# A change to a kernel

A Trainium2 kernel in Tile. Each change is traced through the code before it is run; then its result is given, and at the end why.

## The inputs

From the reference program:

~~~python
D_MODEL = 1024
BATCH = 1
SEQ = 1024
DEPTH = 1
CHUNK = 64
Q_BLOCK = 128
A_HEADS = 8
A_HEAD_DIM = D_MODEL // 16
A_WIDTH = A_HEADS * A_HEAD_DIM
POOL_WINDOWS = (2, 4, 8, 16)
POOL_GROUPS = len(POOL_WINDOWS)
POOL_WIDTH = D_MODEL // 4
POOL_GROUP_DIM = POOL_WIDTH // POOL_GROUPS
CONV_WIDTH = D_MODEL // 4
CONV_K = 3
N_BRANCH = 3
MIX_WIDTH = A_WIDTH + POOL_WIDTH + CONV_WIDTH
D_FF = 4 * D_MODEL
RMS_EPS = 1e-6
NEG_INF = -1e30
IN_COLS = 3 * A_WIDTH + A_HEADS + POOL_WIDTH + 3 * CONV_WIDTH + N_BRANCH * D_MODEL
kernel_name = 'hybrid_fox_pool_conv_block'
_drawn_inputs = setup_inputs
def setup_inputs(seed: int = 0) -> dict:
    key = jax.random.key(seed)
    ks = jax.random.split(key, 20)
    def nrm(k, shape, std):
        return jax.random.normal(k, shape, jnp.float32) * std
    d = D_MODEL
    branch_row_scale = jnp.concatenate([
        jnp.full((A_WIDTH,), A_WIDTH ** -0.5, jnp.float32),
        jnp.full((POOL_WIDTH,), POOL_WIDTH ** -0.5, jnp.float32),
        jnp.full((CONV_WIDTH,), CONV_WIDTH ** -0.5, jnp.float32)])
    return {
        'x': nrm(ks[0], (BATCH, SEQ, d), 1.0),
        'c': nrm(ks[1], (BATCH, d), 1.0),
        'w_ada': nrm(ks[2], (DEPTH, d, 6 * d), 0.5 * d ** -0.5),
        'b_ada': nrm(ks[3], (DEPTH, 6 * d), 0.02),
        'g_mix_pre': 1.0 + nrm(ks[4], (DEPTH, d), 0.05),
        'g_mix_post': 1.0 + nrm(ks[5], (DEPTH, d), 0.05),
        'g_ff_pre': 1.0 + nrm(ks[6], (DEPTH, d), 0.05),
        'g_ff_post': 1.0 + nrm(ks[7], (DEPTH, d), 0.05),
        'w_in': nrm(ks[8], (DEPTH, d, IN_COLS), d ** -0.5),
        'b_f': 3.0 + nrm(ks[9], (DEPTH, A_HEADS), 0.1),
        'w_pool': nrm(ks[10], (DEPTH, POOL_GROUPS, POOL_GROUP_DIM, POOL_GROUP_DIM), POOL_GROUP_DIM ** -0.5),
        'pool_scale': 1.0 + nrm(ks[11], (DEPTH, POOL_WIDTH), 0.1),
        'conv_w': nrm(ks[12], (DEPTH, CONV_K, CONV_WIDTH), CONV_K ** -0.5),
        'w_branch': nrm(ks[13], (DEPTH, MIX_WIDTH, d), 1.0) * branch_row_scale[None, :, None],
        'w_out': nrm(ks[14], (DEPTH, d, d), d ** -0.5),
        'w_ff1': nrm(ks[15], (DEPTH, d, D_FF), d ** -0.5),
        'w_ff2': nrm(ks[16], (DEPTH, D_FF, d), D_FF ** -0.5),
    }
def setup_inputs(seed=0):
    import zlib
    import numpy as np
    out = dict(_drawn_inputs(seed))
    spreads = {}
    factors = {'g_mix_post': 3.491,
     'g_ff_pre': 3.494,
     'g_ff_post': 4.117,
     'b_f': 64.0,
     'pool_scale': 3.445}
    for name, (base, spread) in spreads.items():
        noise = np.random.default_rng([zlib.crc32(name.encode()), seed]).standard_normal(out[name].shape)
        drawn = base * np.exp(spread * noise) if base else spread * noise
        out[name] = __import__('jax').numpy.asarray(drawn.astype(out[name].dtype))
    for name, factor in factors.items():
        out[name] = (out[name] * factor).astype(out[name].dtype)
    return out
~~~

## The kernel

This version passes the check below.

~~~python
from contextlib import ExitStack
import concourse.bass as bass
import concourse.tile as tile
from concourse import mybir
from concourse.masks import make_identity
from concourse._compat import with_exitstack
F32 = mybir.dt.float32
F32R = mybir.dt.float32r
BF16 = mybir.dt.bfloat16
AF = mybir.ActivationFunctionType
ALU = mybir.AluOpType
P = 128
S = 1024
D = 1024
KT = D // P
NT = S // P
NH = 8
DH = 64
HALF = 512
DFF = 4096
NF = DFF // P
EPS = 1e-6
NEG = -1e30
VA = 4 * DH + NH
VB = 4 * DH
CH = 2
C_BADA, C_GMPRE, C_GMPOST, C_GFPRE, C_GFPOST, C_PS, C_CW = 0, 48, 56, 64, 72, 80, 82
N_COLS = 88
@with_exitstack
def kernel_body(
    ctx: ExitStack,
    tc: tile.TileContext,
    x: bass.AP,
    c: bass.AP,
    w_ada: bass.AP,
    cols: bass.AP,
    b_f: bass.AP,
    w_in: bass.AP,
    w_vf: bass.AP,
    w_pool: bass.AP,
    w_branch: bass.AP,
    w_out: bass.AP,
    w_ff1: bass.AP,
    w_ff2: bass.AP,
    out: bass.AP,
):
    nc = tc.nc
    V, A, G, T = nc.vector, nc.scalar, nc.gpsimd, nc.tensor
    const = ctx.enter_context(tc.tile_pool(name="const", bufs=1))
    small = ctx.enter_context(tc.tile_pool(name="small", bufs=4))
    big = ctx.enter_context(tc.tile_pool(name="big", bufs=1))
    psum = ctx.enter_context(tc.tile_pool(name="psum", bufs=1, space=bass.MemoryType.PSUM))
    dram = ctx.enter_context(tc.tile_pool(name="dram", bufs=1, space=bass.MemoryType.DRAM))
    BUFS = {"H": 16, "B": 16, "M": 8, "raw": 2, "whi": 2, "wlo": 2, "G": 4}
    PBUFS = {"mm": 3, "s": 2, "pt": 2, "av": 1}
    uid = [0]
    def sb(tag, dtype=F32, shape=(P, 1024), name=None):
        uid[0] += 1
        return big.tile(list(shape), dtype, tag=tag, name=f"{name or tag}_{uid[0]}", bufs=BUFS[tag])
    def ps(tag, shape=(P, HALF)):
        uid[0] += 1
        return psum.tile(list(shape), F32, tag=tag, name=f"ps_{tag}_{uid[0]}", bufs=PBUFS[tag])
    def f32(ap):
        return ap.bitcast(F32)
    def split(hi, lo, src):
        A.activation(hi, src, AF.Copy)
        V.tensor_tensor(out=lo, in0=src, in1=f32(hi), op=ALU.subtract)
    def load_w(src):
        raw = sb("raw", name="wr")
        nc.sync.dma_start(raw, src)
        hi = sb("whi", F32R)
        lo = sb("wlo", F32R)
        split(hi, lo, raw)
        return hi, lo
    colt = const.tile([P, N_COLS], F32, name="colt")
    nc.sync.dma_start(colt, cols)
    cb = sb("G", name="cb")
    nc.sync.dma_start(cb, c.broadcast_to([P, D]))
    x_t = [None] * NT
    def load_x(t):
        x_t[t] = sb("B", name="x")
        nc.sync.dma_start(x_t[t], x[t])
    for t in range(4):
        load_x(t)
    ident = const.tile([P, P], F32, name="ident")
    make_identity(nc, ident)
    identb = const.tile([P, P], BF16, name="identb")
    V.tensor_copy(identb, ident)
    maskb = const.tile([P, P], BF16, name="maskb")
    G.memset(maskb, 0.0)
    G.affine_select(out=maskb, in_=maskb, compare_op=ALU.is_ge, fill=NEG, base=0,
                    pattern=[[-1, P]], channel_multiplier=1)
    misc = sb("B", name="misc")
    tri = misc[:, 0:P]
    G.memset(tri, 1.0)
    G.affine_select(out=tri, in_=tri, compare_op=ALU.is_ge, fill=0.0, base=0,
                    pattern=[[1, P]], channel_multiplier=-1)
    ones = misc[:, P:2 * P]
    G.memset(ones, 1.0)
    junk = const.tile([P, D], BF16, name="junk")
    bfb = const.tile([P, NH], F32, name="bfb")
    nc.sync.dma_start(bfb, b_f.broadcast_to([P, NH]))
    modc = const.tile([P, 48], F32, name="modc")
    am = const.tile([P, 8], F32, name="am")
    af = const.tile([P, 8], F32, name="af")
    inv = const.tile([P, 2, 16], F32, name="inv")
    for i in range(16):
        G.memset(inv[:, :, i:i + 1], float(i + 1))
    for g in range(4):
        r0 = (g % 2) * 64
        sl = inv[r0:r0 + 64, g // 2, :]
        V.tensor_scalar(sl, sl, float(2 << g), None, op0=ALU.min)
    V.reciprocal(inv, inv)
    br_d = dram.tile([KT, P, S], F32, name="br_d")
    x2_d = dram.tile([NT, P, D], F32, name="x2_d")
    nck_d = dram.tile([NH, S], F32, name="nck_d")
    gr_d = dram.tile([2, D], F32, name="gr_d")
    sg = sb("G", name="sgc")
    A.activation(sg, cb, AF.Sigmoid)
    V.tensor_tensor(out=cb, in0=cb, in1=sg, op=ALU.mult)
    def ada(i, tag):
        w = sb(tag, name="wa")
        nc.sync.dma_start(w, w_ada[i])
        V.tensor_tensor_reduce(out=junk, in0=w, in1=cb, scale=1.0, scalar=colt[:, C_BADA + i:C_BADA + i + 1],
                               op0=ALU.mult, op1=ALU.add, accum_out=modc[:, i:i + 1])
    def rstd(ssq, r):
        n = ssq.shape[-1]
        v = small.tile([P, n], F32, tag="rv", name="rv")
        u = small.tile([P, n], F32, tag="ru", name="ru")
        V.tensor_scalar(v, ssq, 1.0 / D, EPS, op0=ALU.mult, op1=ALU.add)
        A.activation(u, v, AF.Sqrt)
        V.reciprocal(r, u)
        V.tensor_tensor(out=u, in0=v, in1=r, op=ALU.mult)
        V.tensor_tensor(out=u, in0=u, in1=r, op=ALU.mult)
        V.tensor_scalar(u, u, -0.5, 1.5, op0=ALU.mult, op1=ALU.add)
        V.tensor_tensor(out=r, in0=r, in1=u, op=ALU.mult)
    ssq = const.tile([P, NT], F32, name="ssq")
    rs0 = const.tile([P, NT], F32, name="rs0")
    hT = [[sb("H", F32R, name=f"hT{k}{i}") for i in range(2)] for k in range(KT)]
    wv = [None] * KT
    fl = const.tile([P, NT, NH], F32, name="fl")
    vS = [None] * NT
    def norm_half(hf):
        for t in range(4 * hf, 4 * hf + 4):
            A.activation(junk, x_t[t], AF.Square, accum_out=ssq[:, t:t + 1])
        sl = slice(4 * hf, 4 * hf + 4)
        rstd(ssq[:, sl], rs0[:, sl])
        for t in range(4 * hf, 4 * hf + 4):
            if hf == 0:
                V.tensor_scalar(x_t[t], x_t[t], rs0[:, t:t + 1], None, op0=ALU.mult)
            else:
                G.tensor_scalar(x_t[t], x_t[t], rs0[:, t:t + 1], 0.0, op0=ALU.mult, op1=ALU.add)
    def hT_half(hf, k):
        p = ps("pt")
        for i in range(4):
            T.transpose(p[:, i * P:(i + 1) * P], x_t[4 * hf + i][:, k * P:(k + 1) * P], ident)
        h = sb("G", name="h32", shape=(P, HALF))
        A.activation(h, p, AF.Identity, bias=modc[:, k:k + 1], scale=am[:, k:k + 1])
        cs = slice(hf * HALF, (hf + 1) * HALF)
        split(hT[k][0][:, cs], hT[k][1][:, cs], h)
    def v_chains(hf):
        ts_ = range(4 * hf, 4 * hf + 4)
        tags = {0: ["mm", "mm", "mm", "s"], 1: ["s", "av", "mm", "mm"]}
        for part in range(2):
            c0, n = (0, VA) if part == 0 else (VA, VB)
            for t in ts_:
                p = ps(tags[part][t % 4])
                tk = slice(t * P, (t + 1) * P)
                for k in range(KT):
                    wh, wl = wv[k][:, 0, c0:c0 + n], wv[k][:, 1, c0:c0 + n]
                    hh, hl = hT[k][0][:, tk], hT[k][1][:, tk]
                    T.matmul(p[:, :n], hh, wh, start=(k == 0), stop=False)
                    T.matmul(p[:, :n], hh, wl, start=False, stop=False)
                    T.matmul(p[:, :n], hl, wh, start=False, stop=(k == KT - 1))
                if part == 0:
                    vS[t] = sb("B", F32R, (P, NH, 2, DH), name="vS")
                    V.tensor_tensor(out=fl[:, t, :], in0=p[:, VB:VA], in1=bfb, op=ALU.add)
                hs = slice(4 * part, 4 * part + 4)
                pv = p[:, 0:VB].rearrange("p (h d) -> p h d", h=4)
                A.activation(vS[t][:, hs, 0, :], pv, AF.Copy)
                V.tensor_tensor(out=vS[t][:, hs, 1, :], in0=pv, in1=f32(vS[t][:, hs, 0, :]), op=ALU.subtract)
    norm_half(0)
    for k in range(KT):
        ada(8 + k, "B")
        ada(k, "B")
        V.scalar_tensor_tensor(out=am[:, k:k + 1], in0=modc[:, 8 + k:9 + k], scalar=1.0,
                               in1=colt[:, C_GMPRE + k:C_GMPRE + k + 1], op0=ALU.add, op1=ALU.mult)
        raw = sb("raw", name="wvr", shape=(P, VA + VB))
        nc.sync.dma_start(raw, w_vf[k])
        wv[k] = sb("M", F32R, (P, 2, VA + VB), name="wv")
        split(wv[k][:, 0, :], wv[k][:, 1, :], raw)
        hT_half(0, k)
    for t in range(4, 8):
        load_x(t)
    v_chains(0)
    norm_half(1)
    for k in range(KT):
        hT_half(1, k)
    v_chains(1)
    NFL = NT * NH
    flat = fl.rearrange("p t h -> p (t h)")
    e1, s1, s2, q1, lff, pre_f = (misc[:, 256 + i * NFL:256 + (i + 1) * NFL] for i in range(6))
    ncr = misc[:, 640:640 + P]
    V.tensor_scalar(s1, flat, -1.0, None, op0=ALU.mult)
    V.tensor_tensor(out=s1, in0=s1, in1=flat, op=ALU.min)
    A.activation(e1, s1, AF.Exp)
    V.tensor_scalar(s1, e1, 2.0, None, op0=ALU.add)
    V.reciprocal(s1, s1)
    V.tensor_tensor(out=s1, in0=s1, in1=e1, op=ALU.mult)
    V.tensor_tensor(out=s2, in0=s1, in1=s1, op=ALU.mult)
    V.tensor_scalar(q1, s2, 2.0 / 17, 2.0 / 15, op0=ALU.mult, op1=ALU.add)
    for d in (13, 11, 9, 7, 5, 3, 1):
        V.tensor_tensor(out=q1, in0=q1, in1=s2, op=ALU.mult)
        V.tensor_scalar(q1, q1, 2.0 / d, None, op0=ALU.add)
    V.tensor_tensor(out=q1, in0=q1, in1=s1, op=ALU.mult)
    lf = lff.rearrange("p (t h) -> p t h", h=NH)
    V.tensor_scalar(lff, flat, 0.0, None, op0=ALU.min)
    V.tensor_tensor(out=lff, in0=lff, in1=q1, op=ALU.subtract)
    pre = pre_f.rearrange("p (t h) -> p t h", h=NH)
    V.memset(pre[:, 0, :], 0.0)
    for t in range(1, NT):
        V.tensor_tensor(out=pre[:, t, :], in0=pre[:, t - 1, :], in1=lf[:, t - 1, :], op=ALU.add)
    pc = ps("av")
    T.matmul(pc[:, :NFL], tri, lff, start=True, stop=False)
    T.matmul(pc[:, :NFL], ones, pre_f, start=False, stop=True)
    cum = const.tile([P, NT, NH], F32, name="cum")
    V.tensor_copy(cum.rearrange("p t h -> p (t h)"), pc[:, :NFL])
    pr = ps("pt")
    T.transpose(pr[:NFL, :P], cum.rearrange("p t h -> p (t h)"), ident)
    V.tensor_scalar(ncr[:NFL], pr[:NFL, :P], -1.0, None, op0=ALU.mult)
    nc.sync.dma_start(nck_d.rearrange("h (t k) -> t h k", k=P), ncr[:NFL, :])
    def gemm_T(wts, rhs, ks, hf, tag):
        p = ps(tag)
        cs = slice(hf * HALF, (hf + 1) * HALF)
        wh, wl = wts
        n = len(ks)
        for i, (kw, kr) in enumerate(ks):
            a, b = wh[:, kw * P:(kw + 1) * P], wl[:, kw * P:(kw + 1) * P]
            r0, r1 = rhs[kr][0][:, cs], rhs[kr][1][:, cs]
            T.matmul(p, a, r0, start=(i == 0), stop=False)
            T.matmul(p, a, r1, start=False, stop=False)
            T.matmul(p, b, r0, start=False, stop=(i == n - 1))
        return p
    K8 = [(k, k) for k in range(KT)]
    def proj(m, evac):
        wts = load_w(w_in[m])
        for hf in range(2):
            evac(gemm_T(wts, hT, K8, hf, "mm"), hf, slice(hf * HALF, (hf + 1) * HALF))
    A0, B0 = slice(0, 64), slice(64, 128)
    def qk_pair(p):
        QS = [sb("M", F32R, name="qs") for _ in range(2)]
        KH = [sb("M", F32R, name="kh") for _ in range(2)]
        KL = sb("M", F32R, name="kl")
        def ev_q(pp, hf, cs):
            for h, (own, oth) in enumerate(((A0, B0), (B0, A0))):
                A.activation(QS[h][own, cs], pp[own], AF.Copy, scale=0.125)
                V.scalar_tensor_tensor(out=QS[h][oth, cs], in0=pp[own], scalar=0.125,
                                       in1=f32(QS[h][own, cs]), op0=ALU.mult, op1=ALU.subtract)
        def ev_k(pp, hf, cs):
            for h, (own, oth) in enumerate(((A0, B0), (B0, A0))):
                A.activation(KH[h][own, cs], pp[own], AF.Copy)
                A.activation(KH[h][oth, cs], pp[own], AF.Copy)
                V.tensor_tensor(out=KL[own, cs], in0=pp[own], in1=f32(KH[h][own, cs]), op=ALU.subtract)
        proj(2 * p, ev_q)
        proj(2 * p + 1, ev_k)
        return QS, KH, KL
    def attention(p, QS, KH, KL):
        att = sb("M", name="att")
        for h in range(2):
            hd = 2 * p + h
            own = (A0, B0)[h]
            nck = sb("M", name="nck")
            nc.sync.dma_start(nck, nck_d[hd:hd + 1, :].broadcast_to([P, S]))
            for cq in range(4):
                Pt = []
                for i in (2 * cq, 2 * cq + 1):
                    L = (i + 1) * P
                    pr_ = sb("B", name="prob")
                    if i % 2 == 0:
                        G.memset(pr_[:, L:L + P], 0.0)
                    mx = small.tile([P, 1], F32, tag="mx", name="mx")
                    qs = slice(i * P, (i + 1) * P)
                    npc = (L + HALF - 1) // HALF
                    for pc_ in range(npc):
                        c0 = pc_ * HALF
                        n = min(HALF, L - c0)
                        nn = max(n, 256)
                        s = ps("s")
                        last = pc_ == npc - 1
                        T.matmul(s[:, :nn], QS[h][:, qs], KH[h][:, c0:c0 + nn], start=True, stop=False)
                        T.matmul(s[:, :nn], QS[h][own, qs], KL[own, c0:c0 + nn], start=False, stop=not last)
                        if last:
                            T.matmul(s[:, n - P:n], identb, maskb, start=False, stop=True)
                        V.tensor_tensor_reduce(out=pr_[:, c0:c0 + n], in0=s[:, :n], in1=nck[:, c0:c0 + n],
                                               scale=1.0, scalar=(-3e38 if pc_ == 0 else mx),
                                               op0=ALU.add, op1=ALU.max, accum_out=mx)
                    cq_ = cum[:, i, hd:hd + 1]
                    V.tensor_tensor(out=mx, in0=mx, in1=cq_, op=ALU.add)
                    V.tensor_tensor(out=mx, in0=cq_, in1=mx, op=ALU.subtract)
                    sm = small.tile([P, 1], F32, tag="sm", name="sm")
                    A.activation(pr_[:, :L], pr_[:, :L], AF.Exp, bias=mx, scale=1.0, accum_out=sm)
                    V.reciprocal(sm, sm)
                    G.tensor_scalar(pr_[:, :L], pr_[:, :L], sm, 0.0, op0=ALU.mult, op1=ALU.add)
                    Pt.append(pr_)
                av = ps("av")
                nj = 2 * cq + 2
                for j0 in range(0, nj, 2):
                    pt = ps("pt")
                    for jj in range(2):
                        for qq in range(2):
                            o = jj * 256 + qq * P
                            T.transpose(pt[:, o:o + P], Pt[qq][:, (j0 + jj) * P:(j0 + jj + 1) * P], ident)
                    PT = sb("B", F32R, (P, 2, HALF), name="PT")
                    split(PT[:, 0, :], PT[:, 1, :], pt)
                    for jj in range(2):
                        j = j0 + jj
                        st = vS[j][:, hd, :, :].rearrange("p a d -> p (a d)")
                        for pp in range(2):
                            T.matmul(av[:, :256], st, PT[:, pp, jj * 256:(jj + 1) * 256],
                                     start=(j == 0 and pp == 0), stop=(j == nj - 1 and pp == 1))
                tmp = small.tile([64, 256], F32, tag="t256", name="avt", bufs=1)
                A.activation(tmp, av[B0, :256], AF.Copy)
                V.tensor_tensor(out=att[own, cq * 256:(cq + 1) * 256], in0=av[A0, :256], in1=tmp, op=ALU.add)
        nc.sync.dma_start(br_d[p], att)
    def pool_unit(m):
        u, sA, sB = sb("G", name="pu"), sb("G", name="psa"), sb("G", name="psb")
        def ev(pp, hf, cs):
            A.activation(u[:, cs], pp, AF.Copy)
        proj(8 + m, ev)
        src, cur = u, sA
        sums = {}
        for g in range(2 * m + 2):
            w = 1 << g
            V.tensor_copy(cur[:, 0:w], src[:, 0:w])
            V.tensor_tensor(out=cur[:, w:], in0=src[:, w:], in1=src[:, :S - w], op=ALU.add)
            sums[g] = cur
            src, cur = cur, (sB if cur is sA else sA)
        pm = sums[2 * m]
        for r in range(2):
            g = 2 * m + r
            rows = slice(r * 64, r * 64 + 64)
            sm_, o_ = sums[g][rows], pm[rows]
            V.tensor_tensor(out=o_[:, 0:16], in0=sm_[:, 0:16], in1=inv[rows, m, :], op=ALU.mult)
            V.tensor_tensor(out=o_[:, 0:16], in0=o_[:, 0:16], in1=u[rows, 0:16], op=ALU.subtract)
            V.scalar_tensor_tensor(out=o_[:, 16:], in0=sm_[:, 16:], scalar=1.0 / (2 << g),
                                   in1=u[rows, 16:], op0=ALU.mult, op1=ALU.subtract)
        wp = sb("raw", name="wp", shape=(P, DH))
        nc.sync.dma_start(wp, w_pool[2 * m:2 * m + 2].rearrange("g c d -> (g c) d"))
        wpb = sb("whi", name="wpb", shape=(P, P))
        G.memset(wpb, 0.0)
        for r in range(2):
            rows = slice(r * 64, r * 64 + 64)
            V.tensor_copy(wpb[rows, rows], wp[rows, :])
        o = sb("G", name="po")
        for hf in range(2):
            cs = slice(hf * HALF, (hf + 1) * HALF)
            pp = ps("mm")
            T.matmul(pp, wpb, pm[:, cs], start=True, stop=True)
            A.activation(o[:, cs], pp, AF.Copy, scale=colt[:, C_PS + m:C_PS + m + 1])
        nc.sync.dma_start(br_d[4 + m], o)
    def conv_unit(m):
        u = sb("G", name="cu")
        y = sb("G", name="cy")
        def ev_h(pp, hf, cs):
            A.activation(u[:, cs], pp, AF.Copy)
        def ev_c(pp, hf, cs):
            V.tensor_tensor(out=u[:, cs], in0=pp, in1=u[:, cs], op=ALU.mult)
        def ev_b(pp, hf, cs):
            if hf == 0:
                cw = [colt[:, C_CW + 3 * m + j:C_CW + 3 * m + j + 1] for j in range(3)]
                V.tensor_scalar(y, u, cw[2], None, op0=ALU.mult)
                for d in (1, 2):
                    V.scalar_tensor_tensor(out=y[:, d:], in0=u[:, :S - d], scalar=cw[2 - d], in1=y[:, d:],
                                           op0=ALU.mult, op1=ALU.add)
            V.tensor_tensor(out=y[:, cs], in0=pp, in1=y[:, cs], op=ALU.mult)
        proj(10 + 3 * m, ev_h)
        proj(11 + 3 * m, ev_c)
        proj(12 + 3 * m, ev_b)
        nc.sync.dma_start(br_d[6 + m], y)
    def gate(j, b):
        sg_ = sb("G", name="sig")
        def ev(pp, hf, cs):
            A.activation(sg_[:, cs], pp, AF.Sigmoid)
        proj(16 + 3 * j + b, ev)
        return sg_
    ada_rest = list(range(16, 48))
    def more_ada(n):
        for _ in range(n):
            if ada_rest:
                ada(ada_rest.pop(0), "raw")
    qk = qk_pair(0)
    attention(0, *qk)
    pool_unit(0)
    more_ada(4)
    pool_unit(1)
    more_ada(4)
    qk = qk_pair(1)
    attention(1, *qk)
    conv_unit(0)
    more_ada(8)
    qk = qk_pair(2)
    attention(2, *qk)
    conv_unit(1)
    more_ada(8)
    qk = qk_pair(3)
    attention(3, *qk)
    more_ada(8)
    for k in range(KT):
        V.scalar_tensor_tensor(out=af[:, k:k + 1], in0=modc[:, 32 + k:33 + k], scalar=1.0,
                               in1=colt[:, C_GFPRE + k:C_GFPRE + k + 1], op0=ALU.add, op1=ALU.mult)
    for i, (g0, c0) in enumerate(((16, C_GMPOST), (40, C_GFPOST))):
        gc = const.tile([P, 8], F32, name=f"gc{i}")
        V.tensor_tensor(out=gc, in0=modc[:, g0:g0 + 8], in1=colt[:, c0:c0 + 8], op=ALU.mult)
        pg = ps("pt")
        T.transpose(pg[:8, :P], gc, ident)
        gr = sb("G", shape=(8, P), name="gr")
        V.tensor_copy(gr, pg[:8, :P])
        nc.sync.dma_start(gr_d[i:i + 1, :].rearrange("o (j p) -> (o j) p", p=P), gr)
    br = [None] * KT
    def load_br(k):
        raw = sb("raw", name="brr")
        nc.sync.dma_start(raw, br_d[k])
        hi, lo = sb("B", F32R, name="brh"), sb("B", F32R, name="brl")
        split(hi, lo, raw)
        br[k] = (hi, lo)
    mg = []
    KB = {0: [(k, k) for k in range(4)], 1: [(4, 4), (5, 5)], 2: [(6, 6), (7, 7)]}
    for j in range(KT):
        sig = {b: gate(j, b) for b in (1, 2, 0)}
        if j == 0:
            for k in (4, 5, 6, 7, 0, 1, 2, 3):
                load_br(k)
        wts = load_w(w_branch[j])
        m = sb("M", name="mg")
        tmp = sb("G", name="mt")
        for hf in range(2):
            cs = slice(hf * HALF, (hf + 1) * HALF)
            pp = gemm_T(wts, br, KB[1], hf, "s")
            V.tensor_tensor(out=m[:, cs], in0=pp, in1=sig[1][:, cs], op=ALU.mult)
            pp = gemm_T(wts, br, KB[2], hf, "pt")
            V.tensor_tensor(out=tmp[:, cs], in0=pp, in1=sig[2][:, cs], op=ALU.mult)
            V.tensor_tensor(out=m[:, cs], in0=m[:, cs], in1=tmp[:, cs], op=ALU.add)
            pp = gemm_T(wts, br, KB[0], hf, "s")
            V.tensor_tensor(out=tmp[:, cs], in0=pp, in1=sig[0][:, cs], op=ALU.mult)
            V.tensor_tensor(out=m[:, cs], in0=m[:, cs], in1=tmp[:, cs], op=ALU.add)
        mg.append(m)
    wo = []
    for k in range(KT):
        raw = sb("raw", name="wor")
        nc.sync.dma_start(raw, w_out[k])
        hi, lo = sb("H", F32R, name="woh"), sb("H", F32R, name="wol")
        split(hi, lo, raw)
        wo.append((hi, lo))
    gmb = sb("G", name="gmb")
    nc.sync.dma_start(gmb, gr_d[0:1, :].broadcast_to([P, D]))
    ssy = const.tile([P, NT, 2], F32, name="ssy")
    ssy1 = const.tile([P, NT], F32, name="ssy1")
    rsy = const.tile([P, NT], F32, name="rsy")
    ss2 = const.tile([P, NT], F32, name="ss2")
    rs2 = const.tile([P, NT], F32, name="rs2")
    h2T = [None] * KT
    for tp in range(4):
        xs = []
        for t in (2 * tp, 2 * tp + 1):
            tk = slice(t * P, (t + 1) * P)
            xt = sb("raw" if tp % 2 == 0 else "G", name="x2")
            nc.sync.dma_start(xt, x[t])
            mh = sb("whi", F32R, (P, KT, P), name="mh")
            ml = sb("wlo", F32R, (P, KT, P), name="ml")
            for k in range(KT):
                split(mh[:, k, :], ml[:, k, :], mg[k][:, tk])
            pss = []
            for n in range(2):
                p = ps("mm" if t % 2 == 0 else "s")
                ns = slice(n * HALF, (n + 1) * HALF)
                for k in range(KT):
                    T.matmul(p, mh[:, k, :], wo[k][0][:, ns], start=(k == 0), stop=False)
                    T.matmul(p, mh[:, k, :], wo[k][1][:, ns], start=False, stop=False)
                    T.matmul(p, ml[:, k, :], wo[k][0][:, ns], start=False, stop=(k == KT - 1))
                A.activation(junk[:, ns], p, AF.Square, accum_out=ssy[:, t, n:n + 1])
                pss.append(p)
            V.tensor_tensor(out=ssy1[:, t:t + 1], in0=ssy[:, t, 0:1], in1=ssy[:, t, 1:2], op=ALU.add)
            rstd(ssy1[:, t:t + 1], rsy[:, t:t + 1])
            for n in range(2):
                ns = slice(n * HALF, (n + 1) * HALF)
                y = sb("G", shape=(P, HALF), name="yt")
                V.scalar_tensor_tensor(out=y, in0=pss[n], scalar=rsy[:, t:t + 1], in1=gmb[:, ns],
                                       op0=ALU.mult, op1=ALU.mult)
                V.tensor_tensor(out=xt[:, ns], in0=xt[:, ns], in1=y, op=ALU.add)
            nc.sync.dma_start(x2_d[t], xt)
            A.activation(junk, xt, AF.Square, accum_out=ss2[:, t:t + 1])
            rstd(ss2[:, t:t + 1], rs2[:, t:t + 1])
            V.tensor_scalar(xt, xt, rs2[:, t:t + 1], None, op0=ALU.mult)
            xs.append(xt)
        for k0 in range(0, KT, 2):
            p = ps("pt")
            for kk in range(2):
                for i in range(2):
                    o = kk * 256 + i * P
                    T.transpose(p[:, o:o + P], xs[i][:, (k0 + kk) * P:(k0 + kk + 1) * P], ident)
            for kk in range(2):
                k = k0 + kk
                if h2T[k] is None:
                    h2T[k] = (sb("B", F32R, name="h2h"), sb("B", F32R, name="h2l"))
                h = small.tile([P, 256], F32, tag="t256", name="h2t", bufs=1)
                A.activation(h, p[:, kk * 256:(kk + 1) * 256], AF.Identity,
                             bias=modc[:, 24 + k:25 + k], scale=af[:, k:k + 1])
                cs = slice(tp * 256, (tp + 1) * 256)
                V.tensor_copy(h2T[k][0][:, cs], h)
                V.tensor_tensor(out=h2T[k][1][:, cs], in0=h, in1=f32(h2T[k][0][:, cs]), op=ALU.subtract)
    yacc = [None] * NT
    gfb = sb("G", name="gfb")
    nc.sync.dma_start(gfb, gr_d[1:2, :].broadcast_to([P, D]))
    ssf = const.tile([P, NT, 2], F32, name="ssf")
    ssf1 = const.tile([P, NT], F32, name="ssf1")
    rsf = const.tile([P, NT], F32, name="rsf")
    nch = NF // CH
    for ch in range(nch):
        us, w2 = [], []
        for f in range(ch * CH, (ch + 1) * CH):
            wts = load_w(w_ff1[f])
            uh, ul = sb("H", F32R, name="uh"), sb("H", F32R, name="ul")
            rr = sb("G", name="fr")
            for hf in range(2):
                cs = slice(hf * HALF, (hf + 1) * HALF)
                p = gemm_T(wts, h2T, K8, hf, "mm")
                r = rr[:, cs]
                A.activation(r, p, AF.Relu)
                V.tensor_tensor(out=r, in0=r, in1=r, op=ALU.mult)
                split(uh[:, cs], ul[:, cs], r)
            us.append((uh, ul))
            raw = sb("raw", name="w2r")
            nc.sync.dma_start(raw, w_ff2[f])
            hi, lo = sb("H", F32R, name="w2h"), sb("H", F32R, name="w2l")
            split(hi, lo, raw)
            w2.append((hi, lo))
        last = ch == nch - 1
        for t in range(NT):
            tk = slice(t * P, (t + 1) * P)
            if ch == 0:
                yacc[t] = sb("M", name="yacc")
            for n in range(2):
                ns = slice(n * HALF, (n + 1) * HALF)
                p = ps(("s", "s", "av")[(2 * t + n) % 3])
                for i in range(CH):
                    T.matmul(p, us[i][0][:, tk], w2[i][0][:, ns], start=(i == 0), stop=False)
                    T.matmul(p, us[i][0][:, tk], w2[i][1][:, ns], start=False, stop=False)
                    T.matmul(p, us[i][1][:, tk], w2[i][0][:, ns], start=False, stop=(i == CH - 1))
                if ch == 0:
                    A.activation(yacc[t][:, ns], p, AF.Copy)
                else:
                    V.tensor_tensor(out=yacc[t][:, ns], in0=yacc[t][:, ns], in1=p, op=ALU.add)
                if last:
                    A.activation(junk[:, ns], yacc[t][:, ns], AF.Square, accum_out=ssf[:, t, n:n + 1])
            if last:
                xt = sb("G", name="x2r")
                nc.sync.dma_start(xt, x2_d[t])
                V.tensor_tensor(out=ssf1[:, t:t + 1], in0=ssf[:, t, 0:1], in1=ssf[:, t, 1:2], op=ALU.add)
                rstd(ssf1[:, t:t + 1], rsf[:, t:t + 1])
                for n in range(2):
                    ns = slice(n * HALF, (n + 1) * HALF)
                    ya = yacc[t][:, ns]
                    V.scalar_tensor_tensor(out=ya, in0=ya, scalar=rsf[:, t:t + 1], in1=gfb[:, ns],
                                           op0=ALU.mult, op1=ALU.mult)
                    V.tensor_tensor(out=ya, in0=ya, in1=xt[:, ns], op=ALU.add)
                    nc.sync.dma_start(out[0, tk, ns], ya)
_INS = ["x", "c", "w_ada", "cols", "b_f", "w_in", "w_vf", "w_pool", "w_branch", "w_out", "w_ff1", "w_ff2"]
_OUTS = [((1, 1024, 1024), "float32")]
def _layout(np, inp):
    a = {k: np.asarray(v) for k, v in inp.items()}
    def colv(v, n):
        return v.reshape(n, P).T
    def mtile(w, c0):
        return w.reshape(-1, P, w.shape[-1])[:, :, c0:c0 + P].transpose(1, 0, 2).reshape(P, -1)
    w_in = a["w_in"][0]
    starts = []
    for p in range(4):
        starts += [p * P, 512 + p * P]
    starts += [1544, 1544 + P]
    for m in range(2):
        starts += [1800 + m * P, 2312 + m * P, 2056 + m * P]
    for j in range(KT):
        starts += [2568 + b * 1024 + j * P for b in (0, 1, 2)]
    wr = w_in.reshape(KT, P, -1)
    cols = [colv(a["b_ada"][0], 48), colv(a["g_mix_pre"][0], 8), colv(a["g_mix_post"][0], 8),
            colv(a["g_ff_pre"][0], 8), colv(a["g_ff_post"][0], 8), colv(a["pool_scale"][0], 2),
            a["conv_w"][0].reshape(3, 2, P).transpose(2, 1, 0).reshape(P, 6)]
    return {
        "x": a["x"].reshape(NT, P, D),
        "c": a["c"],
        "w_ada": a["w_ada"][0].reshape(D, 48, P).transpose(1, 2, 0),
        "cols": np.concatenate(cols, axis=1),
        "b_f": a["b_f"],
        "w_in": np.stack([mtile(w_in, s) for s in starts]),
        "w_vf": np.concatenate([wr[:, :, 1024:1280], wr[:, :, 1536:1544], wr[:, :, 1280:1536]], axis=2),
        "w_pool": a["w_pool"][0],
        "w_branch": np.stack([mtile(a["w_branch"][0], j * P) for j in range(KT)]),
        "w_out": a["w_out"][0].reshape(KT, P, D),
        "w_ff1": np.stack([mtile(a["w_ff1"][0], f * P) for f in range(NF)]),
        "w_ff2": a["w_ff2"][0].reshape(NF, P, D),
    }
def kernel(**inputs):
    import numpy as _np
    import concourse.bacc as _bacc
    import concourse.tile as _tile
    from concourse import mybir as _mybir
    from concourse.bass_utils import run_bass_kernel_spmd as _run
    nc = _bacc.Bacc("TRN2", target_bir_lowering=False, num_devices=1)
    laid = _layout(_np, inputs)
    arrays, args = {}, []
    for name in _INS:
        a = _np.ascontiguousarray(laid[name])
        arrays[f"in_{name}_dram"] = a
        args.append(nc.dram_tensor(f"in_{name}_dram", a.shape, _mybir.dt.from_np(a.dtype), kind="ExternalInput").ap())
    for i, (shape, dtype) in enumerate(_OUTS):
        dt = _mybir.dt.from_np(_np.dtype(dtype))
        args.append(nc.dram_tensor(f"out_{i}_dram", shape, dt, kind="ExternalOutput").ap())
    with _tile.TileContext(nc) as tc:
        kernel_body(tc, *args)
    r = _run(nc, [arrays], core_ids=[0])
    return r.results[0]["out_0_dram"]
~~~

## The check

Each version is built for the chip and then run in the instruction-level simulator with its race detector on. The run must end, and the outputs must be finite and agree with the reference within bounds. A version can fail by a data race, a semaphore race, a deadlock, NaN or inf, wrong values, a read of memory that it has not written, or a refusal by the build. The simulator fills memory that was never written with NaN and refuses most reads of bytes that still belong to an earlier tile. Tile gives a tile its slot at its first write; tiles of one tag take their slots in the order in which the code first writes them, while other ready work may be reordered; a deadlock over slots is found when the kernel is built.

## Change 1, to the kernel above

~~~diff
--- before.py
+++ after.py
@@ -36,7 +36,8 @@
     cols: bass.AP,
     b_f: bass.AP,
     w_in: bass.AP,
-    w_vf: bass.AP,
+    w_va: bass.AP,
+    w_vb: bass.AP,
     w_pool: bass.AP,
     w_branch: bass.AP,
     w_out: bass.AP,
@@ -72,34 +73,34 @@
         lo = sb("wlo", F32R)
         split(hi, lo, raw)
         return hi, lo
-    colt = const.tile([P, N_COLS], F32, name="colt")
-    nc.sync.dma_start(colt, cols)
-    cb = sb("G", name="cb")
-    nc.sync.dma_start(cb, c.broadcast_to([P, D]))
+    ccol = const.tile([P, KT], F32, name="ccol")
+    nc.sync.dma_start(ccol, c)
     x_t = [None] * NT
     def load_x(t):
         x_t[t] = sb("B", name="x")
         nc.sync.dma_start(x_t[t], x[t])
     for t in range(4):
         load_x(t)
+    colt = const.tile([P, N_COLS], F32, name="colt")
+    nc.sync.dma_start(colt, cols)
+    bfb = const.tile([P, NH], F32, name="bfb")
+    nc.sync.dma_start(bfb, b_f.broadcast_to([P, NH]))
     ident = const.tile([P, P], F32, name="ident")
     make_identity(nc, ident)
+    misc = sb("B", name="misc")
+    ones = misc[:, 0:P]
+    V.memset(ones, 1.0)
+    tri = misc[:, P:2 * P]
+    G.memset(tri, 1.0)
+    G.affine_select(out=tri, in_=tri, compare_op=ALU.is_ge, fill=0.0, base=0,
+                    pattern=[[1, P]], channel_multiplier=-1)
     identb = const.tile([P, P], BF16, name="identb")
-    V.tensor_copy(identb, ident)
+    G.tensor_copy(identb, ident)
     maskb = const.tile([P, P], BF16, name="maskb")
     G.memset(maskb, 0.0)
     G.affine_select(out=maskb, in_=maskb, compare_op=ALU.is_ge, fill=NEG, base=0,
                     pattern=[[-1, P]], channel_multiplier=1)
-    misc = sb("B", name="misc")
-    tri = misc[:, 0:P]
-    G.memset(tri, 1.0)
-    G.affine_select(out=tri, in_=tri, compare_op=ALU.is_ge, fill=0.0, base=0,
-                    pattern=[[1, P]], channel_multiplier=-1)
-    ones = misc[:, P:2 * P]
-    G.memset(ones, 1.0)
     junk = const.tile([P, D], BF16, name="junk")
-    bfb = const.tile([P, NH], F32, name="bfb")
-    nc.sync.dma_start(bfb, b_f.broadcast_to([P, NH]))
     modc = const.tile([P, 48], F32, name="modc")
     am = const.tile([P, 8], F32, name="am")
     af = const.tile([P, 8], F32, name="af")
@@ -109,15 +110,25 @@
     for g in range(4):
         r0 = (g % 2) * 64
         sl = inv[r0:r0 + 64, g // 2, :]
-        V.tensor_scalar(sl, sl, float(2 << g), None, op0=ALU.min)
+        G.tensor_scalar(sl, sl, float(2 << g), None, op0=ALU.min)
     V.reciprocal(inv, inv)
+    sc = const.tile([P, KT], F32, name="sc")
+    A.activation(sc, ccol, AF.Exp, scale=-1.0)
+    V.tensor_scalar(sc, sc, 1.0, None, op0=ALU.add)
+    V.reciprocal(sc, sc)
+    V.tensor_tensor(out=sc, in0=sc, in1=ccol, op=ALU.mult)
+    cdg = sb("G", name="cdg")
+    cb = sb("G", name="cb")
+    for k in range(KT):
+        V.tensor_scalar(cdg[:, k * P:(k + 1) * P], ident, sc[:, k:k + 1], None, op0=ALU.mult)
+    for n in range(2):
+        pcb = ps("pt")
+        T.matmul(pcb, ones, cdg[:, n * HALF:(n + 1) * HALF], start=True, stop=True)
+        V.tensor_copy(cb[:, n * HALF:(n + 1) * HALF], pcb)
     br_d = dram.tile([KT, P, S], F32, name="br_d")
     x2_d = dram.tile([NT, P, D], F32, name="x2_d")
     nck_d = dram.tile([NH, S], F32, name="nck_d")
     gr_d = dram.tile([2, D], F32, name="gr_d")
-    sg = sb("G", name="sgc")
-    A.activation(sg, cb, AF.Sigmoid)
-    V.tensor_tensor(out=cb, in0=cb, in1=sg, op=ALU.mult)
     def ada(i, tag):
         w = sb(tag, name="wa")
         nc.sync.dma_start(w, w_ada[i])
@@ -128,8 +139,8 @@
         v = small.tile([P, n], F32, tag="rv", name="rv")
         u = small.tile([P, n], F32, tag="ru", name="ru")
         V.tensor_scalar(v, ssq, 1.0 / D, EPS, op0=ALU.mult, op1=ALU.add)
-        A.activation(u, v, AF.Sqrt)
-        V.reciprocal(r, u)
+        A.activation(u, v, AF.Ln)
+        A.activation(r, u, AF.Exp, scale=-0.5)
         V.tensor_tensor(out=u, in0=v, in1=r, op=ALU.mult)
         V.tensor_tensor(out=u, in0=u, in1=r, op=ALU.mult)
         V.tensor_scalar(u, u, -0.5, 1.5, op0=ALU.mult, op1=ALU.add)
@@ -137,7 +148,8 @@
     ssq = const.tile([P, NT], F32, name="ssq")
     rs0 = const.tile([P, NT], F32, name="rs0")
     hT = [[sb("H", F32R, name=f"hT{k}{i}") for i in range(2)] for k in range(KT)]
-    wv = [None] * KT
+    wvA = [None] * 4
+    wvB = [None] * 4
     fl = const.tile([P, NT, NH], F32, name="fl")
     vS = [None] * NT
     def norm_half(hf):
@@ -158,45 +170,78 @@
         A.activation(h, p, AF.Identity, bias=modc[:, k:k + 1], scale=am[:, k:k + 1])
         cs = slice(hf * HALF, (hf + 1) * HALF)
         split(hT[k][0][:, cs], hT[k][1][:, cs], h)
-    def v_chains(hf):
-        ts_ = range(4 * hf, 4 * hf + 4)
-        tags = {0: ["mm", "mm", "mm", "s"], 1: ["s", "av", "mm", "mm"]}
-        for part in range(2):
-            c0, n = (0, VA) if part == 0 else (VA, VB)
-            for t in ts_:
-                p = ps(tags[part][t % 4])
-                tk = slice(t * P, (t + 1) * P)
-                for k in range(KT):
-                    wh, wl = wv[k][:, 0, c0:c0 + n], wv[k][:, 1, c0:c0 + n]
-                    hh, hl = hT[k][0][:, tk], hT[k][1][:, tk]
-                    T.matmul(p[:, :n], hh, wh, start=(k == 0), stop=False)
-                    T.matmul(p[:, :n], hh, wl, start=False, stop=False)
-                    T.matmul(p[:, :n], hl, wh, start=False, stop=(k == KT - 1))
-                if part == 0:
-                    vS[t] = sb("B", F32R, (P, NH, 2, DH), name="vS")
-                    V.tensor_tensor(out=fl[:, t, :], in0=p[:, VB:VA], in1=bfb, op=ALU.add)
-                hs = slice(4 * part, 4 * part + 4)
-                pv = p[:, 0:VB].rearrange("p (h d) -> p h d", h=4)
-                A.activation(vS[t][:, hs, 0, :], pv, AF.Copy)
-                V.tensor_tensor(out=vS[t][:, hs, 1, :], in0=pv, in1=f32(vS[t][:, hs, 0, :]), op=ALU.subtract)
+    def v_chain(t, part, tag):
+        n = VA if part == 0 else VB
+        p = ps(tag)
+        tk = slice(t * P, (t + 1) * P)
+        for k in range(KT):
+            w = (wvA, wvB)[part][k // 2]
+            wh, wl = w[:, k % 2, 0, :], w[:, k % 2, 1, :]
+            hh, hl = hT[k][0][:, tk], hT[k][1][:, tk]
+            T.matmul(p[:, :n], hh, wh, start=(k == 0), stop=False)
+            T.matmul(p[:, :n], hh, wl, start=False, stop=False)
+            T.matmul(p[:, :n], hl, wh, start=False, stop=(k == KT - 1))
+        if part == 0:
+            vS[t] = sb("B", F32R, (P, NH, 2, DH), name="vS")
+            V.tensor_tensor(out=fl[:, t, :], in0=p[:, VB:VA], in1=bfb, op=ALU.add)
+        hs = slice(4 * part, 4 * part + 4)
+        pv = p[:, 0:VB].rearrange("p (h d) -> p h d", h=4)
+        A.activation(vS[t][:, hs, 0, :], pv, AF.Copy)
+        V.tensor_tensor(out=vS[t][:, hs, 1, :], in0=pv, in1=f32(vS[t][:, hs, 0, :]), op=ALU.subtract)
+    def pool_split(hi, lo, src):
+        G.tensor_scalar(hi, src, 1.0, 0.0, op0=ALU.mult, op1=ALU.add)
+        G.tensor_tensor(out=lo, in0=src, in1=f32(hi), op=ALU.subtract)
     norm_half(0)
+    pu, uw = [None] * 2, [None] * 2
     for k in range(KT):
         ada(8 + k, "B")
         ada(k, "B")
         V.scalar_tensor_tensor(out=am[:, k:k + 1], in0=modc[:, 8 + k:9 + k], scalar=1.0,
                                in1=colt[:, C_GMPRE + k:C_GMPRE + k + 1], op0=ALU.add, op1=ALU.mult)
-        raw = sb("raw", name="wvr", shape=(P, VA + VB))
-        nc.sync.dma_start(raw, w_vf[k])
-        wv[k] = sb("M", F32R, (P, 2, VA + VB), name="wv")
-        split(wv[k][:, 0, :], wv[k][:, 1, :], raw)
+        if k % 2 == 0:
+            wvA[k // 2] = sb("M", F32R, (P, 2, 2, VA), name="wva")
+        raw = sb("raw", name="wvr", shape=(P, VA))
+        nc.sync.dma_start(raw, w_va[k])
+        pool_split(wvA[k // 2][:, k % 2, 0, :], wvA[k // 2][:, k % 2, 1, :], raw)
         hT_half(0, k)
+        if k < 2:
+            uw[k] = load_w(w_in[8 + k])
+            pu[k] = sb("G", name="pu")
+    for k2 in range(4):
+        raw = sb("raw", name="wvr", shape=(P, 2, VB))
+        nc.sync.dma_start(raw, w_vb[k2])
+        wvB[k2] = sb("M", F32R, (P, 2, 2, VB), name="wvb")
+        pool_split(wvB[k2][:, :, 0, :], wvB[k2][:, :, 1, :], raw)
     for t in range(4, 8):
         load_x(t)
-    v_chains(0)
+    def gemm_T(wts, rhs, ks, hf, tag):
+        p = ps(tag)
+        cs = slice(hf * HALF, (hf + 1) * HALF)
+        wh, wl = wts
+        n = len(ks)
+        for i, (kw, kr) in enumerate(ks):
+            a, b = wh[:, kw * P:(kw + 1) * P], wl[:, kw * P:(kw + 1) * P]
+            r0, r1 = rhs[kr][0][:, cs], rhs[kr][1][:, cs]
+            T.matmul(p, a, r0, start=(i == 0), stop=False)
+            T.matmul(p, a, r1, start=False, stop=False)
+            T.matmul(p, b, r0, start=False, stop=(i == n - 1))
+        return p
+    K8 = [(k, k) for k in range(KT)]
+    for t, tag in zip(range(4), ("mm", "mm", "mm", "s")):
+        v_chain(t, 0, tag)
+    for m, tag in zip(range(2), ("s", "av")):
+        A.activation(pu[m][:, 0:HALF], gemm_T(uw[m], hT, K8, 0, tag), AF.Copy)
+    for t, tag in zip(range(4), ("mm", "mm", "mm", "s")):
+        v_chain(t, 1, tag)
     norm_half(1)
     for k in range(KT):
         hT_half(1, k)
-    v_chains(1)
+    for t, tag in zip(range(4, 8), ("mm", "mm", "mm", "s")):
+        v_chain(t, 0, tag)
+    for m, tag in zip(range(2), ("s", "av")):
+        A.activation(pu[m][:, HALF:S], gemm_T(uw[m], hT, K8, 1, tag), AF.Copy)
+    for t, tag in zip(range(4, 8), ("mm", "mm", "mm", "s")):
+        v_chain(t, 1, tag)
     NFL = NT * NH
     flat = fl.rearrange("p t h -> p (t h)")
     e1, s1, s2, q1, lff, pre_f = (misc[:, 256 + i * NFL:256 + (i + 1) * NFL] for i in range(6))
@@ -229,19 +274,6 @@
     T.transpose(pr[:NFL, :P], cum.rearrange("p t h -> p (t h)"), ident)
     V.tensor_scalar(ncr[:NFL], pr[:NFL, :P], -1.0, None, op0=ALU.mult)
     nc.sync.dma_start(nck_d.rearrange("h (t k) -> t h k", k=P), ncr[:NFL, :])
-    def gemm_T(wts, rhs, ks, hf, tag):
-        p = ps(tag)
-        cs = slice(hf * HALF, (hf + 1) * HALF)
-        wh, wl = wts
-        n = len(ks)
-        for i, (kw, kr) in enumerate(ks):
-            a, b = wh[:, kw * P:(kw + 1) * P], wl[:, kw * P:(kw + 1) * P]
-            r0, r1 = rhs[kr][0][:, cs], rhs[kr][1][:, cs]
-            T.matmul(p, a, r0, start=(i == 0), stop=False)
-            T.matmul(p, a, r1, start=False, stop=False)
-            T.matmul(p, b, r0, start=False, stop=(i == n - 1))
-        return p
-    K8 = [(k, k) for k in range(KT)]
     def proj(m, evac):
         wts = load_w(w_in[m])
         for hf in range(2):
@@ -265,11 +297,11 @@
         proj(2 * p + 1, ev_k)
         return QS, KH, KL
     def attention(p, QS, KH, KL):
-        att = sb("M", name="att")
+        att = sb("B", name="att")
         for h in range(2):
             hd = 2 * p + h
             own = (A0, B0)[h]
-            nck = sb("M", name="nck")
+            nck = sb("B", name="nck")
             nc.sync.dma_start(nck, nck_d[hd:hd + 1, :].broadcast_to([P, S]))
             for cq in range(4):
                 Pt = []
@@ -323,10 +355,7 @@
                 V.tensor_tensor(out=att[own, cq * 256:(cq + 1) * 256], in0=av[A0, :256], in1=tmp, op=ALU.add)
         nc.sync.dma_start(br_d[p], att)
     def pool_unit(m):
-        u, sA, sB = sb("G", name="pu"), sb("G", name="psa"), sb("G", name="psb")
-        def ev(pp, hf, cs):
-            A.activation(u[:, cs], pp, AF.Copy)
-        proj(8 + m, ev)
+        u, sA, sB = pu[m], sb("G", name="psa"), sb("B", name="psb")
         src, cur = u, sA
         sums = {}
         for g in range(2 * m + 2):
@@ -351,7 +380,7 @@
         for r in range(2):
             rows = slice(r * 64, r * 64 + 64)
             V.tensor_copy(wpb[rows, rows], wp[rows, :])
-        o = sb("G", name="po")
+        o = sums[2 * m + 1]
         for hf in range(2):
             cs = slice(hf * HALF, (hf + 1) * HALF)
             pp = ps("mm")
@@ -389,22 +418,16 @@
             if ada_rest:
                 ada(ada_rest.pop(0), "raw")
     qk = qk_pair(0)
-    attention(0, *qk)
-    pool_unit(0)
-    more_ada(4)
-    pool_unit(1)
-    more_ada(4)
-    qk = qk_pair(1)
-    attention(1, *qk)
-    conv_unit(0)
-    more_ada(8)
-    qk = qk_pair(2)
-    attention(2, *qk)
-    conv_unit(1)
-    more_ada(8)
-    qk = qk_pair(3)
-    attention(3, *qk)
-    more_ada(8)
+    for p in range(4):
+        attention(p, *qk)
+        if p < 3:
+            qk = qk_pair(p + 1)
+        if p < 2:
+            pool_unit(p)
+        if p == 3:
+            conv_unit(0)
+            conv_unit(1)
+        more_ada(12)
     for k in range(KT):
         V.scalar_tensor_tensor(out=af[:, k:k + 1], in0=modc[:, 32 + k:33 + k], scalar=1.0,
                                in1=colt[:, C_GFPRE + k:C_GFPRE + k + 1], op0=ALU.add, op1=ALU.mult)
@@ -564,7 +587,7 @@
                                            op0=ALU.mult, op1=ALU.mult)
                     V.tensor_tensor(out=ya, in0=ya, in1=xt[:, ns], op=ALU.add)
                     nc.sync.dma_start(out[0, tk, ns], ya)
-_INS = ["x", "c", "w_ada", "cols", "b_f", "w_in", "w_vf", "w_pool", "w_branch", "w_out", "w_ff1", "w_ff2"]
+_INS = ["x", "c", "w_ada", "cols", "b_f", "w_in", "w_va", "w_vb", "w_pool", "w_branch", "w_out", "w_ff1", "w_ff2"]
 _OUTS = [((1, 1024, 1024), "float32")]
 def _layout(np, inp):
     a = {k: np.asarray(v) for k, v in inp.items()}
@@ -587,12 +610,13 @@
             a["conv_w"][0].reshape(3, 2, P).transpose(2, 1, 0).reshape(P, 6)]
     return {
         "x": a["x"].reshape(NT, P, D),
-        "c": a["c"],
+        "c": a["c"].reshape(KT, P).T,
         "w_ada": a["w_ada"][0].reshape(D, 48, P).transpose(1, 2, 0),
         "cols": np.concatenate(cols, axis=1),
         "b_f": a["b_f"],
         "w_in": np.stack([mtile(w_in, s) for s in starts]),
-        "w_vf": np.concatenate([wr[:, :, 1024:1280], wr[:, :, 1536:1544], wr[:, :, 1280:1536]], axis=2),
+        "w_va": np.concatenate([wr[:, :, 1024:1280], wr[:, :, 1536:1544]], axis=2),
+        "w_vb": wr[:, :, 1280:1536].reshape(4, 2, P, VB).transpose(0, 2, 1, 3),
         "w_pool": a["w_pool"][0],
         "w_branch": np.stack([mtile(a["w_branch"][0], j * P) for j in range(KT)]),
         "w_out": a["w_out"][0].reshape(KT, P, D),
~~~

### Trace

1. Hunks in order.
 - Inputs: `w_vf` splits into `w_va` and `w_vb`.
 - Prologue: `c` arrives as `ccol` [P, 8]. `colt` and `bfb` load after x. `ones` and `tri` swap places in `misc`. `identb` and the `min` on `inv` move to GpSimd.
 - `sc`, `cdg`, `cb`: a matmul broadcast in tag `pt`, with two tiles in tag G.
 - `rstd`: Ln and Exp replace Sqrt and reciprocal.
 - V weights: `wvA` and `wvB` (tag M, 4 each), split on GpSimd. `v_chain` handles one tile and part.
 - Pool projection: moved early through `uw` (`whi`/`wlo`) and `pu` (tag G).
 - `gemm_T` and `K8`: moved up.
 - `att` and `nck`: M to B. `psb`: G to B. `po`: becomes `sums[2*m+1]`.
 - Driver loop and `_layout`: reordered and adapted.

2. The broadcast. `a["c"].reshape(KT, P).T` gives ccol[p,k] = c[128k+p]. `sc` is ccol/(1+exp(-ccol)), which is silu. `cdg[:, k*P:(k+1)*P]` is ident times `sc[:, k:k+1]`, so column 128k+j is nonzero only at partition j. `T.matmul(pcb, ones, cdg[...])` sums over partitions and gives sc[j,k] on every row. Its N is 512 fp32, one bank of `pt`. `start=True, stop=True` clears the bits first. `ones` is written by `V.memset` before this, and `ident` by `make_identity`. All eight k fill `cdg` before the matmul, and both n fill `cb` before the first `ada`. The values match the old `cb`.

3. `misc`. `ones` is 0:128 and `tri` 128:256. The later scratch starts at 256, six blocks of 64 end at 640, and `ncr` takes 640:768. Nothing overlaps, and `affine_select` touches only `tri`.

4. `rstd`. u = ln v, then r = exp(-0.5 u) = v^-0.5, and v is at least EPS. The DVE lines then overwrite `u` after Exp has read it; this is a WAR that Tile tracks. The Newton step r(1.5 - 0.5 v r²) remains and squares away the table error of a few hundred ULP. Ln and Exp are ordinary table functions. No value fault.

5. Weight layout. `w_va[k]` is 256 V columns plus 8 forget columns, and `p[:, VB:VA]` reads 256:264. `w_vb` reshapes (8,128,256) to (4,2,128,256) and transposes to (4,128,2,256), matching raw `(P, 2, VB)`. k=0 reads `wvB[0][:,0]`, k=5 reads `wvB[2][:,1]`, k=7 reads `wvB[3][:,1]`; all are written by `pool_split` earlier. For A, k=1 fills half 1 of `wvA[0]`, and k=7 fills half 1 of `wvA[3]`.

6. `pool_split` on GpSimd. Its operands are `raw`, `hi`, `lo`, all SBUF, so the PSUM ban is not met. `hi` is written as F32R, so rounding happens at that write, and `lo` subtracts what was really stored. Even if GpSimd rounded differently, hi+lo still restores src. The second op reads what the first wrote on the same cores' partitions, and Tile adds the wait.

7. `G.tensor_scalar(sl, sl, float(2 << g), None, op0=ALU.min)`. The other GpSimd calls give a second op `0.0 ... add`; is the one-op form refused? Its operand is 64 partitions of SBUF from 0 or 64, fp32. The Trainium skill does not say that it is illegal, and no printed line decides it. It stays a small risk. `G.tensor_copy(identb, ident)` casts SBUF to SBUF, an operation that the skill's GPSIMD reference lists for that engine.

8. Tag G, 4 slots, by first write: `cdg`, `cb`, eight `h32`, then `pu0`, `pu1` (the tile() call is in the loop, but the first write is `A.activation(pu[m][:, 0:HALF]...)`), eight more `h32`, `psa`. `cdg` ends at the second broadcast matmul. In the second half `cb`, `pu0`, `pu1` hold three slots and `h32` cycles through the fourth, each freed by its own `split`. In `pool_unit(0)`: cb, pu0, pu1, psa are exactly four. In `pool_unit(1)`, pu0 is gone. `more_ada(12)` gives 12, 12, 8, so `cb` ends after p=2. The convs hold `cu`, `cy`. Gates need three plus `mt`. No cycle.

9. Tag M, 8 slots: wvA 4 and wvB 4 fill it; they end with `v_chain(7, 1)`. No M tile is first written in between. Attention now uses 5 (QS 2, KH 2, KL). The next pair takes 3 free slots and the remaining two wait for attention p, which is written earlier and needs nothing from p+1. `mg` takes 8 after attention 3.

10. Tag B, 16 slots. Early: x 4, misc, rotating `wa`; then x4-7, misc and 8 vS make 13. Attention: vS 8, nck, two prob, PT, att make 13, with three to spare for overlap. `psb` adds one between attentions. The 16 `brh`/`brl` come after the last read of vS and the last `att` DMA. Closed.

11. `whi`/`wlo`, 2 each: `uw[0]` and `uw[1]` occupy both until the hf=1 `gemm_T`. Between, no `load_w` runs: `wvr` takes `raw`, and V weights live in M. `raw` itself is freed by each split. The `mm, mm, mm, s` then `s, av` rotation only needs evacuations written directly after each chain. PSUM is still 3+2+2+1 = 8 banks.

12. `pool_unit`. m=0: sums {0: sA, 1: sB}, pm = sA, o = sB. m=1: sA, sB, sA, sB, so pm = sA and o = sB again. Does writing `o` destroy needed sums? Row group r=1 reads sB into pm on DVE, then the matmul reads pm, then `A.activation(o[:, cs], pp...)` writes. Row group r=0 reads only sA and u. All reads of sB come earlier in the code, so Tile orders the write. `pu[m]` has both halves filled.

13. Driver. br_d[4], [5] come from pool units, [6], [7] from convs after attention 3, all before `load_br`. `ada` indices 16..47 are all done before `af` and `gc`. `_INS` order matches the arguments. `gemm_T` is defined before its first use.

14. Space, bytes per partition. H 65536, B 65536, M 8 × max(4096, 2·2·264·4 = 4224) = 33792, raw/whi/wlo 24576, G 16384: 205824. Old const: colt 352, ident 512, identb and maskb 512, junk 2048, modc 192, inv 128, fl and cum 512, ssy and ssf 128, and thirteen 32-byte tiles 416: 4800. New: ccol 32, sc 32. small: four tags × 4 × 32 = 512, plus t256 1024: 1536. Total 212224. The limit is about 212,800. It fits by about 600 bytes. The old total is 211648, so growth is 576. Any hidden constants of the builder would have to exceed about 600 bytes to break it; no printed line shows them.

15. Weighing. No fault follows from the values, slots, or orderings. The narrowest places are the about 600 spare bytes, closed by the sum in step 14, and the one-op GpSimd `min`. The riskiest new access is the write of `o` over `sums[2*m+1]`, closed by `T.matmul(pp, wpb, pm[:, cs], ...)` standing after all DVE reads of sB. The forecast is a pass, with a build refusal as the main alternative.

Verdict before the run: it passes the check (chance of passing: 82 in 100).

### Result

The version passed the check.

## Why change 1 passed

A near version deadlocked:

~~~text
DeadlockException: Deadlock detected!
Tile psb_258_1876 (needed by I-1879, InstTensorCopy from kernel.py::363) is waiting for a slot of tag 'G' of pool 'big' (bufs=4); all of that tag's slots are held by cb_7_131, psa_257_1875, pu_35_213, pu_44_240.
Tile whi_378_2534 (needed by I-2536, InstActivation from kernel.py::67) is waiting for a slot of tag 'whi' of pool 'big' (bufs=2); all of that tag's slots are held by whi_373_2470, wpb_260_1889.
Tile wa_389_2630 (needed by I-2631, InstDMACopy from kernel.py::134) is waiting for a slot of tag 'raw' of pool 'big' (bufs=2); all of that tag's slots are held by wp_384_2616, wr_377_2532.
[cut]
~~~

From that version to this one:

~~~diff
--- before.py
+++ after.py
@@ -356,5 +356,5 @@
         nc.sync.dma_start(br_d[p], att)
     def pool_unit(m):
-        u, sA, sB = pu[m], sb("G", name="psa"), sb("G", name="psb")
+        u, sA, sB = pu[m], sb("G", name="psa"), sb("B", name="psb")
         src, cur = u, sA
         sums = {}
@@ -381,5 +381,5 @@
             rows = slice(r * 64, r * 64 + 64)
             V.tensor_copy(wpb[rows, rows], wp[rows, :])
-        o = sb("G", name="po")
+        o = sums[2 * m + 1]
         for hf in range(2):
             cs = slice(hf * HALF, (hf + 1) * HALF)
~~~

The easiest place to break is `pool_unit(0)` with tag `G`, which has 4 slots. `pu[0]` and `pu[1]` were first written by the early pool projections. `cb` must survive for `more_ada(12)`, which the loop calls after `pool_unit(0)`, and `pu[1]` must survive until `pool_unit(1)`. With `psa` the four slots are full, and `psa` itself is still read after `psb` is written.

The line that keeps it right is `u, sA, sB = pu[m], sb("G", name="psa"), sb("B", name="psb")`. Tag `B` has room: 8 `vS` tiles stay, and attention adds at most `nck`, two `prob`, one `PT` and `att`, so 13 of 16 without overlap.

The near version took `psb` from `G`. Its message names exactly that wait: `psb_258_1876`, with all slots held by `cb_7_131`, `psa_257_1875`, `pu_35_213` and `pu_44_240`. None can be freed before `psb` is written. The waits on `whi` and `raw` belong to the same cycle: `wpb_260_1889` is held for a matmul that needs the pool sums, and `cb_7_131` for the `ada` calls, whose `wa_389_2630` waits for `raw`.

Writing the output into `sums[2 * m + 1]` is sound because its DVE reads stand earlier. It is likely not what removed the deadlock: `pu[0]` has its last read before `po` would be written (not run alone). The rule is the stated slot rule, applied to counts in the code.

On a chip. No chip run of this version is shown, and a pass in the simulator leaves that open.

The trace in hindsight. The forecast was right. Step 8 decided it with "cb, pu0, pu1, psa are exactly four", and step 10 placed `psb` in `B`.

Step 9 is false in "they end with `v_chain(7, 1)`": the four `wvA` tiles have their last read in `v_chain(7, 0)`, and only `wvB` lasts to part 1. Step 12 is false in "Row group r=0 reads only sA and u": it also reads `inv[rows, m, :]`. Neither changes the result.

The byte sum recounts to 212224, about 600 under about 212,800. The pass settles for the build the doubts of steps 7 and 14, the one-op `G.tensor_scalar` with `min` and unseen builder constants; both rested on undecided builder behaviour.

To carry over. When a projection is moved early so that its result tile outlives other work, count the tiles of its tag that are live at each later first write, including those kept for a call further down the loop.
